# A change to a kernel

A Trainium2 kernel in Tile. Each change is traced through the code before it is run; then its result is given, and at the end why.

## The inputs

From the reference program:

~~~python
D_MODEL = 2048
BATCH = 1
SEQ = 256
DEPTH = 1
D_MIX = D_MODEL
D_SSM = D_MIX // 2
D_ATTN = D_MIX - D_SSM
HEAD_DIM = 64
N_HEADS = D_ATTN // HEAD_DIM
SSM_GROUP = 16
N_SSM_GROUPS = D_SSM // SSM_GROUP
SSM_STATE = 64
DILATIONS = ((128, 1), (512, 4), (2048, 16))
D_FF = ((8 * D_MODEL // 3 + 127) // 128) * 128
DT_MIN = 0.001
DT_MAX = 0.1
EPS = 1e-6
NEG_INF = -1e30
_first_inputs = first_inputs
_narrow_inputs = first_inputs
GRID_W = 64
CTX_LEN = 256
NH_A = 8
DK_A = 128
DV_A = 256
QK_A = NH_A * DK_A
V_A = NH_A * DV_A
CONV_W = 3
CHUNK = 64
M_INIT = -1e30
NH_B = 16
NKV_B = 4
HD_B = 128
Q_B = NH_B * HD_B
KV_B = NKV_B * HD_B
ROT_HALF = HD_B // 2
ROPE_THETA = 10000.0
Q_BLOCK = 128
ALPHA = (2 * DEPTH) ** 0.25
BETA = (8 * DEPTH) ** -0.25
KV_WIDTHS = (2 * QK_A, V_A, 4 * NH_A, KV_B, KV_B)
N_KV = 2 * QK_A + V_A + 4 * NH_A + 2 * KV_B
OUT_WIDTHS = (V_A, V_A, Q_B, Q_B, 2 * D_MODEL)
N_IN = N_KV + 2 * V_A + 2 * Q_B + 2 * D_MODEL
_drawn_inputs = setup_inputs
def setup_inputs(seed=0):
    out = dict(first_inputs(seed))
    for name, value in second_inputs(seed + 1).items():
        if name != "x":
            out[name + "_2"] = value
    return out
def setup_inputs(seed=0):
    import zlib
    import numpy as np
    out = dict(_drawn_inputs(seed))
    spreads = {}
    factors = {}
    for name, (base, spread) in spreads.items():
        noise = np.random.default_rng([zlib.crc32(name.encode()), seed]).standard_normal(out[name].shape)
        drawn = base * np.exp(spread * noise) if base else spread * noise
        out[name] = __import__('jax').numpy.asarray(drawn.astype(out[name].dtype))
    for name, factor in factors.items():
        out[name] = (out[name] * factor).astype(out[name].dtype)
    return out
~~~

## The kernel

This version passes the check below. Parts that the changes do not touch are left out, as marked.

~~~python
import math
from itertools import chain
import numpy as np
from concourse import mybir
import concourse.bass as bass
import concourse.tile as tile
F32 = mybir.dt.float32
F32R = mybir.dt.float32r
I32 = mybir.dt.int32
AF = mybir.ActivationFunctionType
OP = mybir.AluOpType
AX = mybir.AxisListType
PSUM = bass.MemoryType.PSUM
DRAM = bass.MemoryType.DRAM
P = 128
D = 2048
T = 256
FF = 5504
EPS = 1e-6
class Nul:
    def __getattr__(self, name):
        return self
    def __call__(self, *a, **k):
        return self
    def __getitem__(self, i):
        return self
    def __enter__(self):
        return self
    def __exit__(self, *a):
        return False
class Parts(tuple):
    pass
class Stream:
    RAW = 3
    HI = 4
    LO = 3
    def __init__(self, K, plan):
        self.K, self.plan = K, plan
        self.off, at = {}, {}
        for key in plan or []:
            if key not in self.off:
                name, k0, nk, n0, w = key
                self.off[key] = at.get(name, 0)
                at[name] = at.get(name, 0) + P * nk * w
        self.units = []
        for p, (name, k0, nk, n0, w) in enumerate(plan or []):
            for u in range(0, nk, 2):
                self.units.append((p, u, min(2, nk - u), w))
        self.asked, self.cur = [], 0
        self.nd = self.nh = self.ns = 0
        self.raw, self.parts = {}, {}
    def ask(self, key):
        if self.plan is None:
            self.asked.append(key)
        else:
            assert self.plan[len(self.asked)] == key, (key, self.plan[len(self.asked)])
            self.asked.append(key)
    def load(self, upto):
        K = self.K
        while self.nd < min(upto, len(self.plan)):
            key = self.plan[self.nd]
            name, k0, nk, n0, w = key
            r = K.raw.tile([P, 2048], F32, tag="raw", name="raw")
            src = K.a["w_" + name]
            ap = bass.AP(tensor=src.tensor, offset=src.offset + self.off[key], ap=[[nk * w, P], [1, nk * w]])
            K.nc.sync.dma_start(r[:, :nk * w], ap)
            self.raw[self.nd] = r
            self.nd += 1
    def round(self, upto):
        K = self.K
        while self.nh < min(upto, len(self.units)):
            p, u, nu, w = self.units[self.nh]
            if u == 0:
                self.load(p + self.RAW)
                self.raw.pop(p - 2, None)
            raw = self.raw[p][:, u * w:u * w + nu * w]
            hi = K.wpool.tile([P, 1024], F32R, tag="whi", name="whi", bufs=self.HI + 1)
            K.nc.scalar.activation(hi[:, :nu * w], raw, AF.Copy)
            self.parts[self.nh] = hi, raw, nu * w
            self.nh += 1
    def split(self, upto):
        K = self.K
        while self.ns < min(upto, len(self.units)):
            hi, raw, n = self.parts[self.ns]
            lo = K.wpool.tile([P, 1024], F32R, tag="wlo", name="wlo", bufs=self.LO + 1)
            K.nc.vector.tensor_sub(lo[:, :n], raw, hi[:, :n].bitcast(F32))
            self.parts[self.ns] = hi, lo
            self.ns += 1
    def unit(self):
        if self.plan is None:
            return Nul(), Nul()
        i = self.cur
        self.cur += 1
        self.round(i + 1 + min(self.HI, i + 1))
        self.split(i + 1 + min(self.LO, i + 1))
        return self.parts.pop(i)
class Core:
    def __init__(self, nc, tc, a, plan):
        self.nc, self.tc, self.a = nc, tc, a
        self.dry = plan is None
        self.stream = Stream(self, plan)
        self.now = 0
        self.later = []
        self.side = []
        self.load = 0.0
        self.share = 1350.0
    def pools(self, ctx):
        tp = lambda **k: ctx.enter_context(self.tc.tile_pool(**k))
        self.raw = tp(name="raw", bufs=Stream.RAW)
        self.wpool = tp(name="wpool", bufs=1)
        self.big = tp(name="big", bufs=10)
        self.mid = tp(name="mid", bufs=10)
        self.con = tp(name="con", bufs=1)
        self.sm = tp(name="sm", bufs=4)
        self.accp = tp(name="accp", bufs=2, space=PSUM)
        self.tps = tp(name="tps", bufs=4, space=PSUM)
        self.dram = tp(name="scr", bufs=1, space=DRAM)
    def b8(self, name, shape=(P, 2048), dt=F32):
        return self.big.tile(list(shape), dt, tag="b8", name=name)
    def m4(self, name, shape=(P, 1024), dt=F32):
        return self.mid.tile(list(shape), dt, tag="m4", name=name)
    def t1(self, name, shape=(P, 256), dt=F32):
        return self.sm.tile(list(shape), dt, tag="t1", name=name, bufs=6)
    def t2(self, name, shape=(P, 514), dt=F32):
        return self.sm.tile(list(shape), dt, tag="t2", name=name, bufs=3)
    def s(self, name, shape, dt=F32, bufs=4):
        return self.sm.tile(list(shape), dt, tag=name, name=name, bufs=bufs)
    def c(self, name, shape, dt=F32):
        return self.con.tile(list(shape), dt, tag=name, name=name)
    def ps(self, name="tp", shape=(P, 512)):
        return self.tps.tile(list(shape), F32, tag="tp", name=name)
    def defer(self, ticks, fn):
        self.later.append([self.now + ticks, fn])
    def spawn(self, gen, first=False):
        task = [self.now, gen, False]
        self.side.insert(0 if first else len(self.side), task)
        return task
    def step(self, task):
        try:
            r = next(task[1])
        except StopIteration:
            task[2] = True
            self.side.remove(task)
            return 0.0
        cost, lag = r if isinstance(r, tuple) else (r, 0)
        task[0] = self.now + lag
        return cost
    def tick(self):
        self.now += 1
        due = [l for l in self.later if l[0] <= self.now]
        self.later = [l for l in self.later if l[0] > self.now]
        for _, fn in due:
            fn()
        self.load = max(0.0, self.load - self.share)
        for task in list(self.side):
            while not task[2] and task[0] <= self.now and self.load < self.share:
                self.load += self.step(task)
    def flush(self):
        while self.later:
            l = min(self.later, key=lambda l: l[0])
            self.later.remove(l)
            l[1]()
    def finish(self, *tasks):
        while not all(task[2] for task in tasks):
            self.now += 1
            for task in tasks:
                if not task[2]:
                    self.step(task)
    def gemm(self, form, name, kts, n0, w, xT, evac, early=False):
        nc = self.nc
        acc = self.accp.tile([P, 2, 512], F32, tag="acc", name="acc")
        i, nK = 0, len(kts)
        while i < nK:
            ks = kts[i:i + (2 if early and i < 4 else 4)]
            self.stream.ask((name, ks[0], len(ks), n0, w))
            for u0 in range(0, len(ks), 2):
                hi, lo = self.stream.unit()
                for j in range(min(2, len(ks) - u0)):
                    xh, xl = xT[ks[u0 + j]]
                    first, last = i == 0, i == nK - 1
                    wh, wl = hi[:, j * w:(j + 1) * w], lo[:, j * w:(j + 1) * w]
                    if form == "B":
                        for t in range(2):
                            ts = slice(t * 128, t * 128 + 128)
                            o = acc[:, t, :w]
                            nc.tensor.matmul(o, xh[:, ts], wh, start=first, stop=False)
                            nc.tensor.matmul(o, xh[:, ts], wl, start=False, stop=False)
                            nc.tensor.matmul(o, xl[:, ts], wh, start=False, stop=last)
                    else:
                        for n in range(w // 128):
                            ns = slice(n * 128, n * 128 + 128)
                            o = acc[:, n // 2, n % 2 * 256:n % 2 * 256 + 256]
                            sk = dict(skip_group_check=True)
                            nc.tensor.matmul(o, wh[:, ns], xh, start=first and n % 2 == 0, stop=False, **sk)
                            nc.tensor.matmul(o, wh[:, ns], xl, start=False, stop=False, **sk)
                            nc.tensor.matmul(o, wl[:, ns], xh, start=False, stop=last, **sk)
                    i += 1
                self.tick()
        evac(acc)
    def new_xT(self, n=16, name="xT"):
        out = {}
        for k0 in range(0, n, 8):
            h = self.b8(name + "h", (P, 8, 256), F32R)
            l = self.b8(name + "l", (P, 8, 256), F32R)
            for k in range(min(8, n - k0)):
                out[k0 + k] = Parts((h[:, k, :], l[:, k, :]))
                out[k0 + k].two = tuple(z[:, k:min(k + 2, 8), :] for z in (h, l))
        return out
    def to_xT(self, src, kts, xT, gain=None):
        nc = self.nc
        for i in range(0, len(kts), 2):
            pair = kts[i:i + 2]
            p = self.ps("tr")
            for j, kt in enumerate(pair):
                for t in range(2):
                    o = j * 256 + t * 128
                    nc.tensor.transpose(p[:, o:o + 128], src(kt, t), self.ident[:])
            if gain is None and len(pair) == 2:
                hi, lo = xT[pair[0]].two
                p3 = p[:].rearrange("p (a b) -> p a b", a=2)
                nc.scalar.activation(hi, p3, AF.Copy)
                nc.vector.tensor_sub(lo, p3, hi.bitcast(F32))
                continue
            pj = lambda j: p[:, j * 256:j * 256 + 256]
            for j, kt in enumerate(pair):
                nc.scalar.activation(xT[kt][0], pj(j), AF.Copy, scale=gain(kt) if gain else 1.0)
            for j, kt in enumerate(pair):
                hi, lo = xT[kt]
                if gain is None:
                    nc.vector.tensor_sub(lo, pj(j), hi.bitcast(F32))
                else:
                    nc.vector.scalar_tensor_tensor(lo, pj(j), gain(kt), hi.bitcast(F32), op0=OP.mult, op1=OP.subtract)
    def rsqrt(self, x, shape, name):
        v = self.nc.vector
        i = self.s(name + "i", shape, I32)
        y = self.s(name + "y", shape)
        t = self.s(name + "t", shape)
        v.tensor_scalar(i[:], x.bitcast(I32), 1, None, op0=OP.logical_shift_right)
        v.tensor_scalar(y[:].bitcast(I32), i[:], -1.0, float(0x5f3759df), op0=OP.mult, op1=OP.add)
        for _ in range(3):
            v.tensor_mul(t[:], y[:], y[:])
            v.scalar_tensor_tensor(t[:], t[:], -0.5, x, op0=OP.mult, op1=OP.mult)
            v.scalar_tensor_tensor(y[:], t[:], 1.5, y[:], op0=OP.add, op1=OP.mult)
        return y
def chunks(total, w=512):
    return [(n, min(w, total - n)) for n in range(0, total, w)]
class Norm:
    def __init__(self, K, name, n):
        self.K, self.name = K, name
        self.ss = K.s(name + "ss", (P, 2, n), bufs=1)
    def add(self, t, i, x):
        j = self.K.m4("junk", (P, 512))
        self.K.nc.scalar.activation(j[:], x, AF.Square, accum_out=self.ss[:, t, i:i + 1])
    def mean(self, width):
        K, v = self.K, self.K.nc.vector
        m = K.s(self.name + "ms", (P, 2), bufs=1)
        v.tensor_reduce(m[:], self.ss[:], axis=AX.X, op=OP.add)
        v.tensor_scalar(m[:], m[:], 1.0 / width, EPS, op0=OP.mult, op1=OP.add)
        return m
    def done(self, width):
        K, m = self.K, self.mean(width)
        return K.rsqrt(m[:], (P, 2), self.name + "r")
def ffn(K, w, xT, rstd, h, finished, before_last=None):
# ... lines 264 to 267 left out
    kx = list(range(16))
    G = {}
    def gate_up(b):
        start, width = blocks[b]
        G[b] = K.new_xT(8, "gT")
        for c0, cw in chunks(width):
# ... lines 274 to 276 left out
            def ev_gate(acc):
                for t in range(2):
                    nc.scalar.activation(sg[:, t, :cw], acc[:, t, :cw], AF.Silu, scale=rstd()[:, t:t + 1])
            def ev_up(acc):
                for t in range(2):
                    nc.vector.scalar_tensor_tensor(g[:, t, :cw], acc[:, t, :cw], rstd()[:, t:t + 1], sg[:, t, :cw],
                                                   op0=OP.mult, op1=OP.mult)
            K.gemm("B", w + "_w_gate", kx, n0, cw, xT, ev_gate, early=w == "ffn1" and n0 == 0)
            K.gemm("B", w + "_w_up", kx, n0, cw, xT, ev_up)
            ks = [c0 // 128 + k for k in range(cw // 128)]
            def turn(g=g, ks=ks, c0=c0, Gb=G[b]):
                K.to_xT(lambda kt, t: g[:, t, kt * 128 - c0:kt * 128 - c0 + 128], ks, Gb)
            K.defer(2, turn)
    def down(b):
        k0, nk = blocks[b][0] // 128, blocks[b][1] // 128
        for i, (n0, nw) in enumerate(chunks(D)):
            def ev(acc):
                for t in range(2):
                    o = h[t][:, n0:n0 + nw]
                    nc.vector.scalar_tensor_tensor(o, acc[:, t, :nw], 0.5, o, op0=OP.mult, op1=OP.add)
                if b == nb - 1:
                    finished(i)
            K.gemm("B", w + "_w_down", [k0 + k for k in range(nk)], n0, nw, {k0 + k: G[b][k] for k in range(nk)}, ev)
# ... lines 300 to 306 left out
MAGIC = 12582912.0
# ... lines 308 to 310 left out
TWO_PI = 6.283185307179586
# ... lines 312 to 328 left out
def ssm_prep(K):
# ... lines 330 to 341 left out
    K.mag = K.c("mag", sh)
    K.turn = K.c("turn", sh)
# ... lines 344 to 376 left out
    o = K.dram.tile([2, P, 32, 32], F32, name="cfold")
    K.cfold = o
# ... lines 379 to 391 left out
    K.steps = K.t1("steps")
    nc.gpsimd.dma_start(K.steps[:], a["steps"])
    K.rot = K.dram.tile([16, P, 1024], F32, name="rot")
# ... lines 395 to 414 left out
def mod_vectors(K):
    nc = K.nc
    K.cs = K.c("cs", (P, 2, 16))
    nc.gpsimd.dma_start(K.cs[:, 0], K.a["c_x"])
    nc.gpsimd.dma_start(K.cs[:, 1], K.a["c_ctx"])
    yield 0, 4
    nc.scalar.activation(K.cs[:], K.cs[:], AF.Silu)
    K.modT = K.c("modT", (P, 2, 2, 16))
    K.gate = K.dram.tile([1, D], F32, name="gate")
# ... lines 424 to 434 left out
            def fetch(kt):
                if kt < 16:
                    raws[kt] = K.m4("mraw")
                    nc.sync.dma_start(raws[kt][:], a["w_mod"][kt * 128:kt * 128 + 128, n0:n0 + 1024])
# ... lines 439 to 468 left out
def layer_stats(K, x, name):
    v = K.nc.vector
    st = K.s(name + "st", (P, 4, 6), bufs=2)
    mv = K.s(name + "mv", (P, 2), bufs=2)
    e = K.s(name + "e", (P, 1), bufs=2)
    for q in range(4):
        v.bn_stats(st[:, q], x[:, q * 512:q * 512 + 512])
    v.bn_aggr(mv[:], st[:].rearrange("p a b -> p (a b)"))
    v.tensor_scalar(e[:], mv[:, 1:2], EPS, None, op0=OP.add)
    return mv, K.rsqrt(e[:], (P, 1), name + "q")
def ctx_norm(K):
    nc, v = K.nc, K.nc.vector
    K.cnorm = K.dram.tile([2, P, D], F32, name="cnorm")
    for t in range(2):
        x = K.b8("ctx")
        nc.gpsimd.dma_start(x[:], K.a["ctx"][t * 128:t * 128 + 128, :])
        yield 0, 3
        mv, r = layer_stats(K, x, "cn")
        yield 3500
        v.tensor_scalar(x[:], x[:], mv[:, 0:1], r[:], op0=OP.subtract, op1=OP.mult)
        nc.gpsimd.dma_start(K.cnorm[t], x[:])
        yield 1200
def token_row(K, r, name):
    nc = K.nc
    p = K.ps("row")
    for t in range(2):
        nc.tensor.transpose(p[:, t * 128:t * 128 + 128], r[:, t:t + 1].to_broadcast([P, P]), K.ident[:])
    row = K.s(name, (P, 256), bufs=1)
    nc.vector.tensor_copy(row[:], p[:, :256])
    return row
class TokenSquares:
    def __init__(self, K, name):
        self.K, self.name = K, name
        self.sum = None
    def add(self, x):
        K = self.K
        sq = K.t1("sq")
        K.nc.scalar.activation(sq[:], x, AF.Square)
        if self.sum is None:
            self.sum = sq
        else:
            K.nc.gpsimd.tensor_add(self.sum[:], self.sum[:], sq[:])
    def done(self, width):
        K, nc = self.K, self.K.nc
        p = K.ps("ssp")
        for t in range(2):
            nc.tensor.matmul(p[:, t:t + 1], self.sum[:, t * 128:t * 128 + 128], K.ones[:, 0:1], start=True, stop=True)
        m = K.s(self.name + "ms", (P, 2), bufs=1)
        nc.vector.tensor_scalar(m[:], p[:, 0:2], 1.0 / width, EPS, op0=OP.mult, op1=OP.add)
        return K.rsqrt(m[:], (P, 2), self.name + "r")
def ssm_states(K, uT):
    nc, v, a = K.nc, K.nc.vector, K.a
    B, C, E = {}, {}, {}
    def fetch(jp):
        if jp >= 16:
            return
        if jp % 2 == 0:
            kt = jp // 2
            B[kt] = K.t1("sB", (P, 2, 128))
            nc.gpsimd.dma_start(B[kt][:], a["s_b"][kt])
            C[kt] = K.t1("sC", (P, 2, 4, 32))
            for i in range(2):
                nc.gpsimd.dma_start(C[kt][:, i], K.cfold[i, :, 4 * kt:4 * kt + 4, :])
        E[jp] = K.m4("rot", (P, 2, 2, 256))
        nc.gpsimd.dma_start(E[jp][:].rearrange("p a b c -> p (a b c)"), K.rot[jp])
    def out(jp, re, im):
        kt, half = divmod(jp, 2)
        p = K.ps("sy")
        for ri, s in enumerate((re, im)):
            for j in range(2):
                q = 32 * (2 * half + j)
                nc.tensor.matmul(p[q:q + 32, :256], C[kt][:, ri, 2 * half + j], s[:, j], start=ri == 0, stop=ri == 1,
                                 skip_group_check=True)
        q = slice(64 * half, 64 * half + 64)
        v.scalar_tensor_tensor(uT[q, kt, :], uT[q, kt, :], K.ssd[q, kt:kt + 1], p[q, :256], op0=OP.mult, op1=OP.add)
# ... lines 544 to 586 left out
def ssm_gelu(K, uT, yT):
    nc, v = K.nc, K.nc.vector
    yT.update(K.new_xT(8, "yT"))
    for k in range(8):
        nc.scalar.activation(uT[:, k], uT[:, k], AF.Gelu_apprx_tanh)
        nc.scalar.activation(yT[k][0], uT[:, k], AF.Copy)
        v.tensor_sub(yT[k][1], uT[:, k], yT[k][0].bitcast(F32))
        if k % 2:
            yield 700
def attend1(K, qT, kT, vt, mix, sq):
    nc, v = K.nc, K.nc.vector
    COLS = (slice(0, 128), slice(128, 384))
    S, PT = {}, {}
    def products(kt):
        ps = [K.ps("ap") for e in range(2)]
        for t in range(2):
            for e in range(2):
                r = slice(64 * e, 64 * e + 64)
                nc.tensor.matmul(ps[e][:, COLS[t]], qT[r, kt, t * 128:t * 128 + 128], kT[r, kt, :128 * (t + 1)],
                                 start=t == 0, stop=True, skip_group_check=True)
        return ps
    def scores(kt, e, p):
# ... lines 609 to 619 left out
        yield 450
    def turn(kt):
        s = S.pop(kt)
        PT[kt] = K.m4("aPT", (P, 2, 384))
        for e in range(2):
            p = K.ps("apt")
            for i in range(3):
                o = slice(i * 128, i * 128 + 128)
                nc.tensor.transpose(p[:, o], s[:, e, o], K.ident[:])
            nc.scalar.activation(PT[kt][:, e], p[:, :384], AF.Copy)
# ... lines 630 to 641 left out
        hi, lo = mix[kt]
# ... lines 643 to 646 left out
    for kt in range(10):
# ... lines 648 to 656 left out
        if 0 <= kt - 1 < 8:
            turn(kt - 1)
            yield 0, 0 if kt < 7 else 2
def conv(K, acc, kts, y, scale):
    nc, v = K.nc, K.nc.vector
    for n, kt in enumerate(kts):
# ... lines 663 to 670 left out
        v.tensor_scalar(y, y, scale, None, op0=OP.mult)
    yield 700
DK = 128.0 ** -0.5
def ctx_columns(K, xT):
    nc, v = K.nc, K.nc.vector
    kx = list(range(16))
    K.ck = K.dram.tile([2, P, 1024], F32, name="ck")
    K.cv = K.dram.tile([2, P, 2048], F32, name="cv")
    K.cb = K.dram.tile([2, P, 1056], F32, name="cb")
    tasks = []
    for i in range(2):
        def after(acc, i=i):
            y = K.m4("cky", (P, 4, 256))
            yield from conv(K, acc, [8 + 4 * i + n for n in range(4)], y[:], DK)
            yield 0, 2
            z = K.m4("ckt", (P, 2, 512))
            for t in range(2):
                p = K.ps("ckp")
                for n in range(4):
                    nc.tensor.transpose(p[:, n * 128:n * 128 + 128], y[:, n, t * 128:t * 128 + 128], K.ident[:])
                nc.scalar.activation(z[:, t], p[:], AF.Copy)
                nc.gpsimd.dma_start(K.ck[t, :, i * 512:i * 512 + 512], z[:, t])
                yield 300
        def ev(acc):
            tasks.append(K.spawn(after(acc), first=True))
        K.gemm("T", "w_in_2", kx, 1024 + 512 * i, 512, xT, ev)
    def keep(dst, n0, w):
        def ev(acc):
            z = K.m4("ckeep", (P, 2, 512))
            nc.scalar.activation(z[:, :, :w], acc[:, :, :w], AF.Copy)
            for t in range(2):
                nc.gpsimd.dma_start(dst[t, :, n0:n0 + w], z[:, t, :w])
        return ev
    for n0 in range(0, 2048, 512):
        K.gemm("B", "w_in_2", kx, 2048 + n0, 512, xT, keep(K.cv, n0, 512))
    for n0, w in ((0, 288), (288, 256)):
        K.gemm("B", "w_in_2", kx, 4096 + n0, w, xT, keep(K.cb, n0, w))
    K.finish(*tasks)
def ctx_values(K, xT):
    nc = K.nc
    def ev(acc):
        z = K.m4("ckeep", (P, 2, 512))
        nc.scalar.activation(z[:], acc[:], AF.Copy)
        for t in range(2):
            nc.gpsimd.dma_start(K.cb[t, :, 544:1056], z[:, t])
    K.gemm("B", "w_in_2", list(range(16)), 4096 + 544, 512, xT, ev)
def ctx_again(K, xT):
    nc, v = K.nc, K.nc.vector
    for q in range(4):
        x = K.m4("ca", (P, 4, 256))
        nc.sync.dma_start(x[:], K.cuT[:, 4 * q:4 * q + 4, :])
        if q % 2 == 0:
            xT.update({4 * q + k: z for k, z in K.new_xT(8, "cT").items()})
        yield 0, 2
        for k in range(4):
            hi, lo = xT[4 * q + k]
            nc.scalar.activation(hi, x[:, k], AF.Copy)
            v.tensor_sub(lo, x[:, k], hi.bitcast(F32))
        yield 1300
def next_norm(K, h, gain, name, xT, R, spill=None):
    N = Norm(K, name, 4)
    def fin(i):
        c = slice(i * 512, i * 512 + 512)
        for t in range(2):
            N.add(t, i, h[t][:, c])
            if spill is not None:
                K.nc.gpsimd.dma_start(spill[t, :, c], h[t][:, c])
        if i == 0:
            xT.update(K.new_xT())
        src = lambda kt, t: h[t][:, kt * 128:kt * 128 + 128]
        K.defer(2, lambda: K.to_xT(src, [4 * i + q for q in range(4)], xT, gain=gain))
        if i == 3:
            R[name] = N.done(D)
    return fin
def constants(K):
    nc, a = K.nc, K.a
    K.ident = K.c("ident", (P, P))
    nc.sync.dma_start(K.ident[:], a["ident"])
    g = K.c("gains", (P, 3, 16))
    nc.gpsimd.dma_start(g[:], a["gains"])
    K.gain = lambda i: (lambda kt: g[:, i, kt:kt + 1])
def constants1(K):
    nc, a = K.nc, K.a
    yield 0, 6
    for name, shape in (("ones", (P, 1)), ("mask1", (P, 384)), ("halfpi", (P, 1)), ("ssd", (P, 8)), ("glub", (P, 8)),
                        ("gain_ssm", (P, 8)), ("gain_attn", (P, 8)), ("convw", (P, 4, 16))):
        t = K.c(name, shape)
        nc.gpsimd.dma_start(t[:], a[name])
        setattr(K, name, t)
def block1(K):
    nc, v, a = K.nc, K.nc.vector, K.a
    kx = list(range(16))
    h = [K.b8(f"h{t}") for t in range(2)]
    constants(K)
    for n in range(4):
        for t in range(2):
            c = slice(n * 512, n * 512 + 512)
            nc.sync.dma_start(h[t][:, c], a["x"][t * 128:t * 128 + 128, c])
        if n < 3 and not K.dry:
            K.stream.load((2, 3, 3)[n])
    xT = K.new_xT()
    N = Norm(K, "n1", 4)
    src = lambda kt, t: h[t][:, kt * 128:kt * 128 + 128]
    R = {}
    for n in range(4):
        turn = lambda n=n: K.to_xT(src, [4 * n + i for i in range(4)], xT, gain=K.gain(0))
        if n:
            K.defer(2 * n - 1, turn)
        else:
            turn()
        for t in range(2):
            K.defer(2 * n + 1, lambda n=n, t=t: N.add(t, n, h[t][:, n * 512:n * 512 + 512]))
    K.defer(8, lambda: R.update(n1=N.done(D)))
    K.share = 1060.0
    early = [K.spawn(chain(constants1(K), mod_vectors(K), ctx_norm(K), ssm_prep(K), mod_rows(K, (0, 1), (0, 1))))]
    K.hspill = K.dram.tile([2, P, D], F32, name="hspill")
    xT2 = {}
    ffn(K, "ffn1", xT, lambda: R["n1"], h, next_norm(K, h, K.gain(1), "n2", xT2, R, K.hspill))
    K.finish(*early)
    K.share = 1600.0
    r2 = R["n2"]
    K.defer(5, lambda: R.update(rb=token_row(K, r2, "rb")))
    uT, qT, kT = (K.b8(n, (P, 8, 256)) for n in ("uT", "qT", "kT"))
    vt = K.b8("vt", (P, 2, 1024))
    def keepT(dst, i):
        def ev(acc):
            for q in range(2):
                o = dst[:, 4 * i + 2 * q:4 * i + 2 * q + 2, :]
                v.tensor_tensor(o, acc[:, q].rearrange("p (a b) -> p a b", a=2), R["rb"][:, None, :].to_broadcast([P, 2, 256]),
                                op=OP.mult)
        return ev
    for dst, n0 in ((uT, 3072), (qT, 0), (kT, 1024)):
        for i in range(2):
            K.gemm("T", "w_in", kx, n0 + 512 * i, 512, xT2, keepT(dst, i))
        if dst is uT:
            ssm = K.spawn(ssm_states(K, uT))
    cT = {}
    K.cuT = K.dram.tile([P, 16, 256], F32, name="cuT")
    def ctx_load(z):
        x = K.m4("cu", (P, 2, 512))
        for t in range(2):
            nc.gpsimd.dma_start(x[:, t], K.cnorm[t, :, z * 512:z * 512 + 512])
        return x
    def ctx_turn(x, k0):
        p = K.ps("tr")
        for j in range(2):
            for t in range(2):
                o = j * 256 + t * 128
                nc.tensor.transpose(p[:, o:o + 128], x[:, t, (k0 % 4 + j) * 128:(k0 % 4 + j) * 128 + 128], K.ident[:])
        x2 = affine(K, p, k0, 1, cT)
        nc.gpsimd.dma_start(K.cuT[:, k0:k0 + 2, :], x2[:])
    def ctx_half(q, x):
        cT.update({8 * q + k: z for k, z in K.new_xT(8, "cT").items()})
        for z in range(2):
            for k in range(2):
                k0 = 8 * q + 4 * z + 2 * k
                K.defer(2 * z + k, lambda y=x[z], k0=k0: ctx_turn(y, k0))
    for i in range(2):
        def ev(acc):
            for t in range(2):
                nc.scalar.activation(vt[:, t, i * 512:i * 512 + 512], acc[:, t], AF.Copy, scale=r2[:, t:t + 1])
# ... lines 832 to 848 left out
    def add_to_h(rr, n0):
        def ev(acc):
            for t in range(2):
                o = h[t][:, n0:n0 + 512]
                v.scalar_tensor_tensor(o, acc[:, t], rr[:, t:t + 1], o, op0=OP.mult, op1=OP.add)
        return ev
    shift = {8 + k: x for k, x in mixA.items()}
    def attn_half(chunk):
        K.gemm("B", "w_out", [8 + k for k in range(8)], 512 * chunk, 512, shift, add_to_h(rA, 512 * chunk))
# ... lines 858 to 880 left out
        def ev(acc):
            tasks.append(K.spawn(glu_out(acc, i), first=True))
# ... lines 883 to 889 left out
    for i, n0 in enumerate(range(0, D, 512)):
        def ev(acc):
            add_to_h(rS, n0)(acc)
            fin(i)
        K.gemm("B", "w_out", list(range(8)), n0, 512, mixS, ev)
    return h, xT3, R
def affine(K, p, kt, row, dst):
    hi, lo = dst[kt].two
    x = K.t2("aff", (P, 2, 256))
    for j in range(2):
        scale, shift = (K.modT[:, row, i, kt + j:kt + j + 1] for i in (1, 0))
        K.nc.scalar.activation(x[:, j], p[:, j * 256:j * 256 + 256], AF.Identity, scale=scale, bias=shift)
    K.nc.vector.tensor_copy(hi, x[:])
    K.nc.vector.tensor_sub(lo, x[:], hi.bitcast(F32))
    return x
NQ, NV, NIF, NOA, NZA, NQB, NZB, NGA, NGB = 0, 2048, 4096, 5152, 7200, 9248, 11296, 13344, 15392
ALPHA = 2.0 ** 0.25
# ... lines 907 to 954 left out
    K.gr = b, a, M
    yield 3500
def rows_to_cols(K, rows, name):
    nc = K.nc
    out = K.s(name, (P, 2, 2, 8), bufs=1)
    p = K.ps("rc")
    for t in range(2):
        for d in range(2):
            o = (t * 2 + d) * 8
            nc.tensor.transpose(p[:, o:o + 8], rows[:, d, t * 128:t * 128 + 128], K.ident[0:8, 0:8])
    nc.vector.tensor_copy(out[:].rearrange("p t d h -> p (t d h)"), p[:, :32])
    return out
def ctx_post(K):
# ... lines 968 to 974 left out
    K.m0 = K.c("m0", (8, 2))
# ... lines 976 to 983 left out
    K.m0c = K.c("m0c", (P, 2, 8))
# ... lines 985 to 988 left out
    K.C0 = K.dram.tile([8, P, 2, 257], F32, name="C0")
# ... lines 990 to 1026 left out
    K.kbT = K.dram.tile([P, 4, 256], F32, name="kbT")
# ... lines 1028 to 1031 left out
def head_rms(K, x, name):
    nc, v = K.nc, K.nc.vector
    sq = K.m4("hsq", (P, 2, 512))
    nc.scalar.activation(sq[:], x[:], AF.Square)
    ss = K.s(name + "ss", (P, 8))
    v.tensor_reduce(ss[:], sq[:].rearrange("p t (h e) -> p (t h) e", h=4), axis=AX.X, op=OP.add)
    v.tensor_scalar(ss[:], ss[:], 1.0 / 128, EPS, op0=OP.mult, op1=OP.add)
    return K.rsqrt(ss[:], (P, 8), name)
# ... lines 1040 to 1096 left out
def attend2(K, lane, lanes, qT, kT, va):
    nc, v = K.nc, K.nc.vector
    def parts(x, hi, lo):
        nc.scalar.activation(hi, x, AF.Copy)
        v.tensor_sub(lo, x, hi.bitcast(F32))
    for g in range(lane, 4, lanes):
        O = K.m4("o2", (P, 2, 512))
# ... lines 1104 to 1106 left out
        for hh in range(4):
# ... lines 1108 to 1124 left out
            PT = K.m4("PT2", (P, 2, 512))
# ... lines 1126 to 1156 left out
    K.pick = K.c("pick", (8, 8), F32R)
# ... lines 1158 to 1160 left out
    K.mg = nM, aT, emT
    yield 100
def mlstm(K, qT, kT):
    nc, v = K.nc, K.nc.vector
    nM, aT, emT = K.mg
    PARTS = ((0, 0, 256), (256, 128, 128)), ((0, 0, 128), (128, 0, 256))
    def fetch(h):
        if h >= 8:
            return None
        x = K.m4("mvc", (P, 4, 257))
        nc.gpsimd.memset(x[:, 0:2, 256:257], 1.0)
        for t in range(2):
            nc.gpsimd.dma_start(x[:, t, 0:256], K.mv[t, :, h * 256:h * 256 + 256])
        nc.gpsimd.dma_start(x[:, 2:4], K.C0[h])
        return x
# ... lines 1176 to 1203 left out
    def rest(h, W, qi, x):
        H = K.t2("mH", (P, 2, 256))
# ... lines 1206 to 1247 left out
def constants2(K):
    nc, a = K.nc, K.a
    for name, shape in (("bif", (P, 32)), ("knw", (P, P)), ("gain_mh", (P, 16))):
        t = K.c(name, shape)
        nc.gpsimd.dma_start(t[:], a[name])
        setattr(K, name, t)
    K.qs = K.c("qs", (P, 2, 2, 16))
# ... lines 1255 to 1257 left out
    K.ropeq, K.ropek = (tab[:, 0], tab[:, 1]), (tab[:, 2], tab[:, 3])
# ... lines 1259 to 1269 left out
def residual_scale(K, ms):
    r = K.rsqrt(ms[:], (P, 2), "n4r")
    out = K.c("rscale", (P, 2))
    K.nc.vector.tensor_scalar(out[:], r[:], ALPHA, None, op0=OP.mult)
    return out
def block2(K, h, R):
    nc, v, a = K.nc, K.nc.vector, K.a
    kx = list(range(16))
# ... lines 1278 to 1281 left out
    def normed(q):
        for k0 in (4 * q, 4 * q + 2):
            p = K.ps("tr")
            for j in range(2):
                for t in range(2):
                    o = j * 256 + t * 128
                    nc.tensor.transpose(p[:, o:o + 128], z[q][:, t, (k0 % 4 + j) * 128:(k0 % 4 + j) * 128 + 128], K.ident[:])
            affine(K, p, k0, 0, uT)
    def norm(q):
        for t in range(2):
            c = slice(q * 512, q * 512 + 512)
            v.tensor_scalar(z[q][:, t], y[t][:, c], *mr[t], op0=OP.subtract, op1=OP.mult)
# ... lines 1294 to 1307 left out
    def ev_a(acc):
        v.tensor_copy(ifx[:], acc[:, :, 0:32])
        nc.scalar.activation(kraw[:, :, 0:256], acc[:, :, 32:288], AF.Copy)
    def ev_b(acc):
        nc.scalar.activation(kraw[:, :, 256:512], acc[:, :, :256], AF.Copy)
        tasks.append(K.spawn(key_norm(K, kraw, K.ropek, kT, 256)))
    def ev_c(acc):
        nc.scalar.activation(va[:, 2:4], acc[:], AF.Copy)
    for (n0, w), ev in (((0, 288), ev_a), ((288, 256), ev_b), ((544, 512), ev_c)):
        K.gemm("B", "w_in_2", kx, NIF + n0, w, uT, ev)
    for c in range(4):
        def ev(acc):
            x = K.m4("qraw", (P, 2, 512))
            nc.scalar.activation(x[:], acc[:], AF.Copy)
            tasks.append(K.spawn(query_prep(K, c, x, qT[c // 2])))
        K.gemm("B", "w_in_2", kx, NQB + 512 * c, 512, uT, ev)
    K.o2 = K.dram.tile([2, P, D], F32, name="o2")
    K.share = 1500.0
    mk, mq = K.b8("mk", (P, 8, 256)), K.b8("mq", (P, 8, 256))
    def ev_conv(dst, kt0):
        def ev(acc):
            y = dst[:, kt0 % 8:kt0 % 8 + 4, :]
            convs.append(K.spawn(conv(K, acc, [kt0 + n for n in range(4)], y, DK if dst is mk else None), first=True))
        return ev
# ... lines 1332 to 1339 left out
    K.mv = K.dram.tile([2, P, D], F32, name="mv")
    for n0 in range(0, D, 512):
        def ev(acc):
            z = K.m4("ckeep", (P, 2, 512))
            nc.scalar.activation(z[:], acc[:], AF.Copy)
            for t in range(2):
                nc.gpsimd.dma_start(K.mv[t, :, n0:n0 + 512], z[:, t])
# ... lines 1347 to 1349 left out
    K.hn = K.dram.tile([2, P, D], F32, name="hn")
    ml = [K.spawn(mlstm(K, mq, mk))]
    def turned(dst, n0, y, gain=None):
        ks = [n0 // 128 + k for k in range(4)]
        if ks[0] % 8 == 0:
            dst.update({ks[0] + k: x for k, x in K.new_xT(8, "wT").items()})
        K.to_xT(lambda kt, t: y[:, t, kt * 128 - n0:kt * 128 - n0 + 128], ks, dst, gain=gain)
    ybT = {}
    for n0 in range(0, D, 512):
# ... lines 1359 to 1363 left out
        def ev(acc):
            th = K.m4("th", (P, 2, 512))
            for t in range(2):
                nc.scalar.activation(th[:, t], acc[:, t], AF.Tanh, scale=0.5)
                v.scalar_tensor_tensor(th[:, t], th[:, t], 1.0, acc[:, t], op0=OP.add, op1=OP.mult)
            v.tensor_mul(o[:], o[:], th[:])
            K.defer(3, lambda n0=n0, o=o: turned(ybT, n0, o))
        K.gemm("B", "w_in_2", kx, NZB + n0, 512, uT, ev)
    K.mb = K.dram.tile([2, P, D], F32, name="mb")
    for n0 in range(0, D, 512):
        th = K.m4("thg", (P, 2, 512))
        def ev_g(acc):
            for t in range(2):
                nc.scalar.activation(th[:, t], acc[:, t], AF.Tanh, scale=0.5)
        def ev_w(acc):
            for t in range(2):
                v.scalar_tensor_tensor(th[:, t], th[:, t], 1.0, acc[:, t], op0=OP.add, op1=OP.mult)
                nc.gpsimd.dma_start(K.mb[t, :, n0:n0 + 512], th[:, t])
        K.gemm("B", "w_in_2", kx, NGB + n0, 512, uT, ev_g)
        K.gemm("B", "w_branch_b_2", kx, n0, 512, ybT, ev_w)
    tg = [K.b8("tg", (P, 2, 1024)) for _ in range(2)]
    for i, n0 in enumerate(range(0, D, 512)):
        def ev(acc):
            for t in range(2):
                nc.scalar.activation(tg[i // 2][:, t, i % 2 * 512:i % 2 * 512 + 512], acc[:, t], AF.Tanh, scale=0.5)
        K.gemm("B", "w_in_2", kx, NGA + n0, 512, uT, ev)
    K.finish(*ml)
    yaT = {}
    for n0 in range(0, D, 512):
# ... lines 1393 to 1395 left out
        def ev_o(acc):
            th = K.m4("th", (P, 2, 512))
            for t in range(2):
                nc.scalar.activation(th[:, t], acc[:, t], AF.Tanh, scale=0.5)
            v.scalar_tensor_tensor(hn[:], th[:], 1.0, hn[:], op0=OP.add, op1=OP.mult)
        def ev_z(acc):
            th = K.m4("th", (P, 2, 512))
            for t in range(2):
                nc.scalar.activation(th[:, t], acc[:, t], AF.Tanh, scale=0.5)
                v.scalar_tensor_tensor(th[:, t], th[:, t], 1.0, acc[:, t], op0=OP.add, op1=OP.mult)
            v.tensor_mul(hn[:], hn[:], th[:])
            K.defer(3, lambda n0=n0, hn=hn: turned(yaT, n0, hn, lambda kt: K.gain_mh[:, kt:kt + 1]))
        K.gemm("B", "w_in_2", kx, NOA + n0, 512, uT, ev_o)
        K.gemm("B", "w_in_2", kx, NZA + n0, 512, uT, ev_z)
    gate = K.b8("gate")
    nc.gpsimd.dma_start(gate[:], K.gate[0:1, :].to_broadcast([P, D]))
    v.tensor_scalar(gate[:], gate[:], 0.25, None, op0=OP.mult)
    mT = {}
    for i, n0 in enumerate(range(0, D, 512)):
        mb = K.m4("mbl", (P, 2, 512))
        for t in range(2):
            nc.gpsimd.dma_start(mb[:, t], K.mb[t, :, n0:n0 + 512])
        def ev(acc):
            m = K.m4("m", (P, 2, 512))
            for t in range(2):
                v.scalar_tensor_tensor(m[:, t], tg[i // 2][:, t, i % 2 * 512:i % 2 * 512 + 512], 1.0, acc[:, t],
                                       op0=OP.add, op1=OP.mult)
            v.scalar_tensor_tensor(m[:], m[:], 0.5, mb[:], op0=OP.mult, op1=OP.add)
            K.defer(2, lambda n0=n0, m=m: turned(mT, n0, m))
        K.gemm("B", "w_branch_a_2", kx, n0, 512, yaT, ev)
    r = [K.b8("r") for _ in range(2)]
    for t in range(2):
        nc.gpsimd.dma_start(r[t][:], K.x1[t])
        K.defer(4 + 2 * t, lambda t=t: v.tensor_scalar(r[t][:], r[t][:], R["r1"][:, t:t + 1], None, op0=OP.mult))
    lnw, x5, wb = K.b8("lnw"), K.b8("x5", (5, D)), K.b8("lnwb", (5, D), F32R)
    nc.gpsimd.dma_start(lnw[:], a["ln_w"].to_broadcast([P, D]))
    nc.gpsimd.dma_start(x5[0:3, :], a["ln_w"].to_broadcast([3, D]))
    nc.gpsimd.dma_start(x5[3:5, :], a["ln_b"].to_broadcast([2, D]))
    m5 = K.s("om5", (5, 2), bufs=1)
    v.tensor_add(m5[:, 0:1], K.ident[0:5, 1:2], K.ident[0:5, 4:5])
    v.tensor_scalar(m5[:, 1:2], m5[:, 0:1], -1.0, 1.0, op0=OP.mult, op1=OP.add)
    K.defer(8, lambda: v.tensor_copy(wb[:], x5[:]))
    K.defer(10, lambda: v.tensor_sub(x5[:], x5[:], wb[:].bitcast(F32)))
    K.defer(12, lambda: v.tensor_scalar(wb[:], wb[:].bitcast(F32), m5[:, 1:2], None, op0=OP.mult))
    K.defer(14, lambda: v.scalar_tensor_tensor(wb[:], x5[:], m5[:, 0:1], wb[:].bitcast(F32), op0=OP.mult, op1=OP.add))
    st = K.t1("ost", (P, 2, 8, 6))
    co = K.s("oco", (P, 2, 5), bufs=1)
    ch = K.s("och", (P, 2), F32R, bufs=1)
    nc.gpsimd.memset(co[:], 1.0)
    for n0, w in chunks(1536) + [(1536, 256), (1792, 256)]:
        def ev(acc):
            c = slice(n0, n0 + w)
            for t in range(2):
                z = K.m4("og2", (P, 512))
                v.tensor_tensor(z[:, :w], acc[:, t, :w], gate[:, c], op=OP.mult)
                v.tensor_add(r[t][:, c], r[t][:, c], z[:, :w])
                for b in range(n0, n0 + w, 256):
                    v.bn_stats(st[:, t, b // 256], r[t][:, b:b + 256])
            for t in range(2):
                nc.gpsimd.tensor_mul(r[t][:, c], r[t][:, c], lnw[:, c])
        K.gemm("B", "w_out_2", kx, n0, w, mT, ev)
    mv = K.s("omv", (P, 2, 2), bufs=1)
    e = K.s("oe", (P, 2), bufs=1)
    for t in range(2):
        v.bn_aggr(mv[:, t], st[:, t].rearrange("p a b -> p (a b)"))
    v.tensor_scalar(e[:], mv[:, :, 1], EPS, None, op0=OP.add)
    q = K.rsqrt(e[:], (P, 2), "oq")
    v.scalar_tensor_tensor(e[:], mv[:, :, 0], -1.0, q[:], op0=OP.mult, op1=OP.mult)
    v.tensor_copy(ch[:], e[:])
    v.tensor_copy(co[:, :, 0:2], ch[:, :, None].bitcast(F32).to_broadcast([P, 2, 2]))
    v.tensor_sub(co[:, :, 2], e[:], ch[:].bitcast(F32))
    p = K.ps("co")
    for t in range(2):
        nc.tensor.transpose(p[0:5, t * 128:t * 128 + 128], co[:, t], K.ident[:])
    L = K.t1("oL", (5, 256), F32R)
    v.tensor_copy(L[:], p[0:5, :256])
    for n0, w in chunks(D):
        c = slice(n0, n0 + w)
        for t in range(2):
            p = K.ps("fo")
            nc.tensor.matmul(p[:], L[:, t * 128:t * 128 + 128], wb[:, c], start=True, stop=True)
            v.scalar_tensor_tensor(r[t][:, c], r[t][:, c], q[:, t:t + 1], p[:], op0=OP.mult, op1=OP.add)
            nc.sync.dma_start(a["out"][t * 128:t * 128 + 128, c], r[t][:, c])
def last_norm(K, h, R):
    nc, v = K.nc, K.nc.vector
    N = Norm(K, "n4", 4)
    K.x1 = K.dram.tile([2, P, D], F32, name="x1")
    g = [K.m4("gfin") for _ in range(2)]
    for i in range(2):
        nc.gpsimd.dma_start(g[i][:], K.a["g_final"][:, i * 1024:i * 1024 + 1024].to_broadcast([P, 1024]))
    st = K.s("fst", (P, 2, 4, 6), bufs=1)
    def fin(i):
        c = slice(i * 512, i * 512 + 512)
        for t in range(2):
            N.add(t, i, h[t][:, c])
            v.tensor_mul(h[t][:, c], h[t][:, c], g[i // 2][:, i % 2 * 512:i % 2 * 512 + 512])
            v.bn_stats(st[:, t, i], h[t][:, c])
            nc.gpsimd.dma_start(K.x1[t, :, c], h[t][:, c])
        if i == 3:
            ms = N.mean(D)
            e = K.s("fe", (P, 2), bufs=1)
            mvs = K.s("fmv", (P, 2, 2), bufs=1)
            for t in range(2):
                v.bn_aggr(mvs[:, t], st[:, t].rearrange("p a b -> p (a b)"))
            v.scalar_tensor_tensor(e[:], ms[:], EPS, mvs[:, :, 1], op0=OP.mult, op1=OP.add)
            q = K.rsqrt(e[:], (P, 2), "fq")
            R["ms"], R["y"] = ms, h
            R["mr"] = [(mvs[:, t, 0:1], q[:, t:t + 1]) for t in range(2)]
    return fin
def program(K):
    from contextlib import ExitStack
    with ExitStack() as ctx:
# ... lines 1508 to 1510 left out
        K.share = 1100.0
# ... lines 1512 to 1514 left out
        def before_last():
            K.finish(post)
            again.append(K.spawn(ctx_again(K, R["cT"])))
            R["tabs"] = [K.spawn(rope_tables(K))]
        again = []
# ... lines 1520 to 1524 left out
def cols(g,n): return np.ascontiguousarray(np.asarray(g).reshape(n,128).T)
def pack(plan,W):
    out={}; seen=set()
    for key in plan:
        if key in seen: continue
        seen.add(key); n,k0,nk,n0,w=key
        out.setdefault(n,[]).append(W[n][k0*128:(k0+nk)*128,n0:n0+w].reshape(nk,128,w).transpose(1,0,2).reshape(-1))
    return {"w_"+n:np.concatenate(v) for n,v in out.items()}
def small(I):
    f=np.float32
    a={"x":I["x"][0],"ctx":I["ctx_2"][0]}
    a["ident"]=np.eye(128,dtype=f); a["ones"]=np.ones((128,1),f)
    t=np.arange(256)[:,None]; s=np.arange(256)[None]; d=t-s
    c=((d>=0)&(d<=128)).astype(int)+((d>=0)&(d%4==0))+((d>=0)&(d%16==0))
# ... lines 1539 to 1545 left out
    st=lambda x: np.ascontiguousarray(x.reshape(32,128).T)
    a["s_lr"]=st(I["ssm_a_re"][0]); a["s_li"]=st(I["ssm_a_im"][0])
    a["s_ld"]=st(np.repeat(I["ssm_log_dt"][0],64))
    for n,k in(("s_cre","ssm_c_re"),("s_cim","ssm_c_im")):
        z=np.zeros((2,64,32,2,16),f)
        C=I[k][0].reshape(32,2,16,64)
# ... lines 1552 to 1579 left out
_W = {
# ... lines 1581 to 1585 left out
def kernel(**inputs):
    import concourse.bacc as bacc
    from concourse.bass_utils import run_bass_kernel_spmd
    I = {k: np.asarray(v) for k, v in inputs.items()}
    dry = Core(Nul(), Nul(), Nul(), None)
# ... lines 1591 to 1597 left out
    aps = {k: nc.dram_tensor(k, v.shape, mybir.dt.from_np(v.dtype), kind="ExternalInput").ap() for k, v in arrays.items()}
    aps["out"] = nc.dram_tensor("out", (T, D), F32, kind="ExternalOutput").ap()
# ... lines 1600 to 1604 left out
~~~

## The check

Each version is built for the chip and then run in the instruction-level simulator with its race detector on. The run must end, and the outputs must be finite and agree with the reference within bounds. A version can fail by a data race, a semaphore race, a deadlock, NaN or inf, wrong values, a read of memory that it has not written, or a refusal by the build. The simulator fills memory that was never written with NaN and refuses most reads of bytes that still belong to an earlier tile. Tile gives a tile its slot at its first write; tiles of one tag take their slots in the order in which the code first writes them, while other ready work may be reordered; a deadlock over slots is found when the kernel is built.

## Change 1, to the kernel above

~~~diff
--- before.py
+++ after.py
@@ -44,11 +44,15 @@
                 at[name] = at.get(name, 0) + P * nk * w
         self.units = []
         for p, (name, k0, nk, n0, w) in enumerate(plan or []):
-            for u in range(0, nk, 2):
-                self.units.append((p, u, min(2, nk - u), w))
+            step = self.step(w)
+            for u in range(0, nk, step):
+                self.units.append((p, u, min(step, nk - u), w))
         self.asked, self.cur = [], 0
         self.nd = self.nh = self.ns = 0
         self.raw, self.parts = {}, {}
+    @staticmethod
+    def step(w):
+        return 4 if w <= 256 else 2
     def ask(self, key):
         if self.plan is None:
             self.asked.append(key)
@@ -173,9 +177,10 @@
         while i < nK:
             ks = kts[i:i + (2 if early and i < 4 else 4)]
             self.stream.ask((name, ks[0], len(ks), n0, w))
-            for u0 in range(0, len(ks), 2):
+            step = self.stream.step(w)
+            for u0 in range(0, len(ks), step):
                 hi, lo = self.stream.unit()
-                for j in range(min(2, len(ks) - u0)):
+                for j in range(min(step, len(ks) - u0)):
                     xh, xl = xT[ks[u0 + j]]
                     first, last = i == 0, i == nK - 1
                     wh, wl = hi[:, j * w:(j + 1) * w], lo[:, j * w:(j + 1) * w]
@@ -197,6 +202,25 @@
                     i += 1
                 self.tick()
         evac(acc)
+    def gemm_apart(self, name, kts, n0, w, xT, evac, mid, at):
+        nc = self.nc
+        acc = self.accp.tile([P, 2, 512], F32, tag="acc", name="acc")
+        ops = []
+        for i in range(0, len(kts), 4):
+            ks = kts[i:i + 4]
+            self.stream.ask((name, ks[0], len(ks), n0, w))
+            for u0 in range(0, len(ks), 4):
+                hi, lo = self.stream.unit()
+                for j in range(4):
+                    ws = slice(j * w, j * w + w)
+                    xh, xl = xT[ks[u0 + j]]
+                    ops += [(xh, hi[:, ws]), (xh, lo[:, ws]), (xl, hi[:, ws])]
+        for t in range(2):
+            for i, (x, z) in enumerate(ops):
+                if t and i == at:
+                    mid()
+                nc.tensor.matmul(acc[:, t, :w], x[:, t * 128:t * 128 + 128], z, start=i == 0, stop=i == len(ops) - 1)
+            evac(acc, t)
     def new_xT(self, n=16, name="xT"):
         out = {}
         for k0 in range(0, n, 8):
@@ -768,6 +792,12 @@
             nc.sync.dma_start(h[t][:, c], a["x"][t * 128:t * 128 + 128, c])
         if n < 3 and not K.dry:
             K.stream.load((2, 3, 3)[n])
+    warm = K.s("warm", (P, 1), bufs=1)
+    v.memset(warm[:], 0.0)
+    nc.scalar.activation(warm[:], warm[:], AF.Copy)
+    if not K.dry:
+        K.stream.round(1)
+        K.stream.split(1)
     xT = K.new_xT()
     N = Norm(K, "n1", 4)
     src = lambda kt, t: h[t][:, kt * 128:kt * 128 + 128]
@@ -1437,45 +1467,67 @@
     K.defer(8, lambda: v.tensor_copy(wb[:], x5[:]))
     K.defer(10, lambda: v.tensor_sub(x5[:], x5[:], wb[:].bitcast(F32)))
     K.defer(12, lambda: v.tensor_scalar(wb[:], wb[:].bitcast(F32), m5[:, 1:2], None, op0=OP.mult))
-    K.defer(14, lambda: v.scalar_tensor_tensor(wb[:], x5[:], m5[:, 0:1], wb[:].bitcast(F32), op0=OP.mult, op1=OP.add))
+    K.defer(13, lambda: v.scalar_tensor_tensor(wb[:], x5[:], m5[:, 0:1], wb[:].bitcast(F32), op0=OP.mult, op1=OP.add))
     st = K.t1("ost", (P, 2, 8, 6))
     co = K.s("oco", (P, 2, 5), bufs=1)
-    ch = K.s("och", (P, 2), F32R, bufs=1)
     nc.gpsimd.memset(co[:], 1.0)
-    for n0, w in chunks(1536) + [(1536, 256), (1792, 256)]:
+    def ev_part(acc, t, n0, w):
+        c = slice(n0, n0 + w)
+        z = K.m4("og2", (P, 512))
+        v.tensor_tensor(z[:, :w], acc[:, t, :w], gate[:, c], op=OP.mult)
+        v.tensor_add(r[t][:, c], r[t][:, c], z[:, :w])
+        for b in range(n0, n0 + w, 256):
+            v.bn_stats(st[:, t, b // 256], r[t][:, b:b + 256])
+    def weigh(t, n0, w):
+        nc.gpsimd.tensor_mul(r[t][:, n0:n0 + w], r[t][:, n0:n0 + w], lnw[:, n0:n0 + w])
+    for n0, w in chunks(1536) + [(1536, 256)]:
         def ev(acc):
-            c = slice(n0, n0 + w)
-            for t in range(2):
-                z = K.m4("og2", (P, 512))
-                v.tensor_tensor(z[:, :w], acc[:, t, :w], gate[:, c], op=OP.mult)
-                v.tensor_add(r[t][:, c], r[t][:, c], z[:, :w])
-                for b in range(n0, n0 + w, 256):
-                    v.bn_stats(st[:, t, b // 256], r[t][:, b:b + 256])
-            for t in range(2):
-                nc.gpsimd.tensor_mul(r[t][:, c], r[t][:, c], lnw[:, c])
+            for t in range(2):
+                ev_part(acc, t, n0, w)
+            for t in range(2):
+                weigh(t, n0, w)
         K.gemm("B", "w_out_2", kx, n0, w, mT, ev)
-    mv = K.s("omv", (P, 2, 2), bufs=1)
-    e = K.s("oe", (P, 2), bufs=1)
-    for t in range(2):
-        v.bn_aggr(mv[:, t], st[:, t].rearrange("p a b -> p (a b)"))
-    v.tensor_scalar(e[:], mv[:, :, 1], EPS, None, op0=OP.add)
-    q = K.rsqrt(e[:], (P, 2), "oq")
-    v.scalar_tensor_tensor(e[:], mv[:, :, 0], -1.0, q[:], op0=OP.mult, op1=OP.mult)
-    v.tensor_copy(ch[:], e[:])
-    v.tensor_copy(co[:, :, 0:2], ch[:, :, None].bitcast(F32).to_broadcast([P, 2, 2]))
-    v.tensor_sub(co[:, :, 2], e[:], ch[:].bitcast(F32))
-    p = K.ps("co")
-    for t in range(2):
-        nc.tensor.transpose(p[0:5, t * 128:t * 128 + 128], co[:, t], K.ident[:])
-    L = K.t1("oL", (5, 256), F32R)
-    v.tensor_copy(L[:], p[0:5, :256])
+    q, L = {}, {}
+    def stats(acc, t):
+        ev_part(acc, t, 1792, 256)
+        weigh(t, 1792, 256)
+        mv = K.s("omv", (P, 2), bufs=2)
+        e, y = K.s("oe", (P, 1), bufs=2), K.s("oqy", (P, 1), bufs=2)
+        i, m = K.s("oqi", (P, 1), I32, bufs=2), K.s("oqt", (P, 1), bufs=2)
+        v.bn_aggr(mv[:], st[:, t].rearrange("p a b -> p (a b)"))
+        v.tensor_scalar(e[:], mv[:, 1:2], EPS, None, op0=OP.add)
+        v.tensor_scalar(i[:], e[:].bitcast(I32), 1, None, op0=OP.logical_shift_right)
+        v.tensor_scalar(y[:].bitcast(I32), i[:], -1.0, float(0x5f3759df), op0=OP.mult, op1=OP.add)
+        v.tensor_scalar(e[:], e[:], -0.5, None, op0=OP.mult)
+        for _ in range(3):
+            v.scalar_tensor_tensor(m[:], y[:], e[:], y[:], op0=OP.mult, op1=OP.mult)
+            v.scalar_tensor_tensor(y[:], m[:], 1.5, y[:], op0=OP.add, op1=OP.mult)
+        q[t] = y
+        v.scalar_tensor_tensor(m[:], mv[:, 0:1], -1.0, y[:], op0=OP.mult, op1=OP.mult)
+        v.tensor_copy(co[:, t, 0:2].bitcast(F32R), m[:].to_broadcast([P, 2]))
+        v.tensor_sub(co[:, t, 2:3], m[:], co[:, t, 0:1])
+    def turn(t):
+        p = K.ps("co")
+        nc.tensor.transpose(p[0:5, :128], co[:, t], K.ident[:])
+        L[t] = K.t1("oL", (5, 128), F32R)
+        v.tensor_copy(L[t][:], p[0:5, :128])
+    K.gemm_apart("w_out_2", kx, 1792, 256, mT, stats, lambda: turn(0), 42)
     for n0, w in chunks(D):
         c = slice(n0, n0 + w)
-        for t in range(2):
-            p = K.ps("fo")
-            nc.tensor.matmul(p[:], L[:, t * 128:t * 128 + 128], wb[:, c], start=True, stop=True)
-            v.scalar_tensor_tensor(r[t][:, c], r[t][:, c], q[:, t:t + 1], p[:], op0=OP.mult, op1=OP.add)
-            nc.sync.dma_start(a["out"][t * 128:t * 128 + 128, c], r[t][:, c])
+        p = K.ps("fo")
+        z = K.m4("oz", (P, 512))
+        nc.scalar.activation(z[:], r[0][:, c], AF.Copy, scale=q[0][:])
+        nc.tensor.matmul(p[:], L[0][:], wb[:, c], start=True, stop=False)
+        nc.tensor.matmul(p[:], K.ident[:], z[:], start=False, stop=True)
+        nc.scalar.activation(r[0][:, c], p[:], AF.Copy)
+        nc.sync.dma_start(a["out"][0:128, c], r[0][:, c])
+    turn(1)
+    for n0, w in chunks(D):
+        c = slice(n0, n0 + w)
+        p = K.ps("fo")
+        nc.tensor.matmul(p[:], L[1][:], wb[:, c], start=True, stop=True)
+        v.scalar_tensor_tensor(r[1][:, c], r[1][:, c], q[1][:], p[:], op0=OP.mult, op1=OP.add)
+        nc.sync.dma_start(a["out"][128:256, c], r[1][:, c])
 def last_norm(K, h, R):
     nc, v = K.nc, K.nc.vector
     N = Norm(K, "n4", 4)
~~~

### Trace

1. The hunks, in order.
 - `Stream.__init__` / `step(w)`: a unit covers 4 k-tiles when `w <= 256`, else 2. Touches tags `raw`, `whi`, `wlo`.
 - `gemm`: the same step in the unit loop, so one `tick()` per wider unit.
 - `gemm_apart` (new): collects all operands, runs 48 matmuls for t=0 into `acc[:, 0]`, then 48 for t=1 into `acc[:, 1]`, with `mid()` at op 42 and an evacuation after each half.
 - `block1`: tile `warm` (P,1), then `round(1)` and `split(1)` issued early.
 - `block2`: a defer moves from 14 to 13; statistics run per t; `och` is removed; `oL` becomes two (5,128) tiles; output rows 0:128 go through an identity matmul and ScalarE; output rows 128:256 keep the old form.

2. Do wider units fit their tiles? At w=256 a unit is 4*256 = 1024 columns, exactly `whi`/`wlo` [P,1024]. At w=288 the step stays 2, giving 576. At 384 it is 768, at 128 it is 512. The raw slice starts at `u * w` with u=0, so 0:1024 of 2048. The planner and `gemm` derive the step from the same function and the same nk, so unit counts agree; early entries of 2 give `min(step, 2)` on both sides. Closed.

3. Can the raw ring lock up now that an entry is a single unit? At `unit()` number i, `round(i+5)` handles unit i+4 in entry p and calls `load(p+3)`, whose newest entry is p+2. With `RAW = 3` that needs the slot of p-1. Entry p-1 holds unit i+3, whose `tensor_sub` is emitted only afterwards by `split(i+4)`, so the load is written before its slot's last reader in code order. Does that reader depend on the load? It reads raw p-1 (already loaded), hi i+3 (already rounded), and a `wlo` slot: with 4 slots, unit i-1's, whose matmuls are already emitted. The round of i+4 reads raw p, loaded two entries before. The load waits on VectorE, and VectorE waits on nothing behind that load: no cycle. The cost is only less prefetch.

4. `gemm_apart` holds four units U0..U3 at once. Let V0..V3 be the units of the 1536 gemm. At V3, round reaches U3: hi holds V3,U0,U1,U2,U3, five of five, taking V2's slot, whose matmuls are emitted. Split reaches U2: lo holds V3,U0,U1,U2, four of four. At U0, split reaches U3 and needs V3's lo slot; V3's matmuls precede it. All four lo and four hi tiles then stay until the t=1 half. This is the last weight gemm, so no further unit asks for a slot. Closed with lo exactly full.

5. Matmul order and banks. The loop gives ops 16*3 = 48. For t=0, i=0 has `start`, i=47 has `stop`; t=1 repeats in the other 2 KiB bank, since `acc` is [P,2,512] fp32. The t=0 evacuation reads bank 0 while t=1 writes bank 1. The Trainium skill's PSUM page makes a collision a matter of one bank and quadrant, so the overlap is allowed. `turn(0)` at op 42 writes a `tp` bank, separate from the open group.

6. Ticks drop: the 1536 gemm gives 16/4 = 4, `gemm_apart` none. Do the tail's defers still run? Three 512-wide gemms give 8 each = 24 ticks; the largest defer is 13. `r[t]` scaling runs at ticks 4 and 6, before the first `ev` at tick 8. The `wb` and `x5` writes run at 8, 10, 12, 13 in order. In `block1` the `defer(8)` that sets `R["n1"]` needs 8 ticks before the first gate evacuation; a 512-wide first chunk gives units 1,1,2,2,2 = 8. The block widths and `gate_up`'s chunk context are left out, so nothing further follows there. Other narrow gemms printed are the 256-wide `w_in_2` columns; `ctx_columns` ends with `K.finish(*tasks)`.

7. `warm` is written by `memset` before the in-place activation reads it. `round(1)` asks `load(3)`, already done for n=1, so no fourth raw slot is taken; `nh` and `ns` become 1 and the later `round(2)` continues from there. The dry core skips both calls, and they ask no keys, so the plan is unchanged.

8. Per-t statistics. `st[:, t]` blocks 0..6 come from the earlier evacuations, block 7 from `ev_part(acc, t, 1792, 256)` just before `bn_aggr`. All eight are written. The root: `i` is formed from e before `e` becomes -0.5e; then m = y*e*y and y = (m+1.5)*y, the same recurrence as `rsqrt`. m is then -mean*y. `co` columns 0 and 1 get the value rounded through F32R, column 2 gets m minus column 0, columns 3 and 4 keep the memset 1.0. The five rows meet the same `wb` rows as before. `co[:, t, 0:2].bitcast(F32R)` is a 4-byte view, so no byte is left over.

9. Output for t=0: z = q*r, p = L0ᵀ·wb, then identityᵀ·z added with `start=False`. The first matmul covers all 128 partitions and 512 columns, so its bits are set everywhere the second adds. Is mixing F32R and F32 in one group a fault? Each matmul's own pair agrees (L/wb F32R, ident/z F32), and both write fp32 to the bank. Both operands start at partition 0, so the row tiles start together. 512 moving columns meets the limit in the Trainium skill's TensorE page. The sum equals r*q + p, as the old VectorE line computed. `activation(..., AF.Copy, scale=AP)` is a form that takes a [P,1] operand.

10. Who writes before each read in the tail? `q[0]` and `L[0]` are set by `stats(0)` and `turn(0)` before the first output loop; `q[1]` at the end of `gemm_apart`, `L[1]` by `turn(1)`. `weigh` on the last 256 columns precedes the reads of r. `ev` closures use n0, w within their own pass. Slots: `t1` holds st and two L of 6; m4 takes one `oz` per trip; big stays at mT 4, gate, r 2, lnw, x5, wb = 10 of 10, as before. Small slots of the tags that the change touches fall from 15 to 11, `warm` included.

11. Weighing: nothing followed to a failure. The riskiest access is the raw load that precedes the split of its slot's old owner; it closes because `split` reads only earlier tiles. Second is the full `wlo` ring, closed by the last position of the gemm. Leftover doubt lies in unseen lines timed by ticks and in the mixed-dtype group. The forecast is that the version passes.

Verdict before the run: it passes the check (chance of passing: 82 in 100).

### Result

The version passed the check. It also gave the right result on a Trainium2 chip.

## Why change 1 passed

A near version deadlocked:

~~~text
DeadlockException: Deadlock detected!
Tile whi_25977 (needed by I-25978, InstActivation from kernel.py::78) is waiting for a slot of tag 'whi' (without tag= or offset=, a tile's tag is its name) of pool 'wpool' (bufs=5); all of that tag's slots are held by whi_25896, whi_25912, whi_25930, whi_25946, whi_25973.
Tile wlo_25979 (needed by I-25980, InstTensorTensor from kernel.py::86) is waiting for a slot of tag 'wlo' (without tag= or offset=, a tile's tag is its name) of pool 'wpool' (bufs=4); all of that tag's slots are held by wlo_25914, wlo_25932, wlo_25948, wlo_25975.
If the tiles on a line above must be live at the same time, raise bufs= for their tag or give some of them another tag.
[cut]
~~~

From that version to this one:

~~~diff
--- before.py
+++ after.py
@@ -45,9 +45,13 @@
         self.units = []
         for p, (name, k0, nk, n0, w) in enumerate(plan or []):
-            for u in range(0, nk, 2):
-                self.units.append((p, u, min(2, nk - u), w))
+            step = self.step(w)
+            for u in range(0, nk, step):
+                self.units.append((p, u, min(step, nk - u), w))
         self.asked, self.cur = [], 0
         self.nd = self.nh = self.ns = 0
         self.raw, self.parts = {}, {}
+    @staticmethod
+    def step(w):
+        return 4 if w <= 256 else 2
     def ask(self, key):
         if self.plan is None:
@@ -174,7 +178,8 @@
             ks = kts[i:i + (2 if early and i < 4 else 4)]
             self.stream.ask((name, ks[0], len(ks), n0, w))
-            for u0 in range(0, len(ks), 2):
+            step = self.stream.step(w)
+            for u0 in range(0, len(ks), step):
                 hi, lo = self.stream.unit()
-                for j in range(min(2, len(ks) - u0)):
+                for j in range(min(step, len(ks) - u0)):
                     xh, xl = xT[ks[u0 + j]]
                     first, last = i == 0, i == nK - 1
@@ -205,7 +210,7 @@
             ks = kts[i:i + 4]
             self.stream.ask((name, ks[0], len(ks), n0, w))
-            for u0 in range(0, len(ks), 2):
+            for u0 in range(0, len(ks), 4):
                 hi, lo = self.stream.unit()
-                for j in range(2):
+                for j in range(4):
                     ws = slice(j * w, j * w + w)
                     xh, xl = xT[ks[u0 + j]]
~~~

The tightest place is `gemm_apart`. It calls `unit()` for every weight piece and builds `ops` before emitting any matmul, and the t=1 half reads every piece again. All pieces of this gemm must therefore be live at once, in `bufs=self.HI + 1` = 5 `whi` slots and `bufs=self.LO + 1` = 4 `wlo` slots.

With `return 4 if w <= 256 else 2`, the 256-wide gemm has 16/4 = 4 units of 4*256 = 1024 columns, exactly one tile each. Four hi and four lo pieces fit, with lo exactly full. The previous gemm's last unit leaves its slots, because its matmuls are already emitted. No later weight gemm asks for more.

The near version used two k-tiles per unit, so 8 units had to be live. Counting its calls: at the second unit, `round` asks for the sixth hi while the first five are held, and `split` asks for the fifth lo while four are held. The message shows just that: five `whi` holders with whi_25977 waiting, and four `wlo` holders with wlo_25979 waiting. Mapping those ids to units is likely, since the message names no unit. The holders are released only by matmuls emitted after all eight units. The rule, a slot stays taken until its tile's last reader, comes from the message and Tile's slot allocation.

The trace in hindsight. The forecast was right. Step 4 decided it: after the units widen, four hi of 5 slots and four lo of 4 slots are held, "lo exactly full", and no later weight gemm follows. The near version's message confirms that these two tags are the limit. Step 2 supplies the matching 1024 columns. 

Step 11 ranked the raw load above the `wlo` ring; the near version shows that the `whi` and `wlo` rings were what broke. The result settles the doubts about the raw ring, and about the F32R and F32 matmuls sharing one accumulation group, in the simulator and in the chip run. Step 6 stopped at the left-out block widths of `ffn`; the pass covers those too.

To carry over. When a change gathers all weight pieces before the first matmul and reads them again in a second pass, count the pieces live at once against each tag's `bufs`, including the prefetched ones; here 4 fit where 8 deadlocked.
